# A change to a kernel

A Trainium2 kernel in raw Bass. Each change is traced through the code before it is run; then its result is given, and at the end why.

## The inputs

From the reference program:

~~~python
D_MODEL = 1024
BATCH = 1
SEQ = 1024
DEPTH = 2
N_MIXERS = 2
N_LRU_LAYERS = (DEPTH + N_MIXERS - 1) // N_MIXERS
N_ATTN_LAYERS = DEPTH // N_MIXERS
N_META = 16
GRID_W = 64
RMS_EPS = 1e-6
D_RNN = D_MODEL
LRU_BLOCKS = 8
LRU_BLOCK_W = D_RNN // LRU_BLOCKS
CONV_W = 4
CONV_PAD_LEFT = 2
LRU_C = 8.0
HEAD_DIM = 128
N_HEADS = D_MODEL // HEAD_DIM
N_KV_HEADS = 2
GQA_GROUP = N_HEADS // N_KV_HEADS
ROPE_AXIS_DIM = HEAD_DIM // 2
ROPE_PAIRS = ROPE_AXIS_DIM // 2
ROPE_THETA = 10000.0
Q_BLOCK = 128
QKV_DIM = (N_HEADS + 2 * N_KV_HEADS) * HEAD_DIM
D_FF = -(-(8 * D_MODEL) // (3 * 256)) * 256
kernel_name = "bidir_hybrid_rglru_axial_gqa_swiglu"
_drawn_inputs = setup_inputs
def setup_inputs(seed: int = 0) -> dict:
    key = jax.random.key(seed)
    ks = jax.random.split(key, 18)
    f32 = jnp.float32
    nrm = lambda k, shape, fan_in: jax.random.normal(k, shape, f32) * (fan_in ** -0.5)
    x = jax.random.normal(ks[0], (BATCH, SEQ, D_MODEL), f32)
    meta_tokens = jax.random.normal(ks[1], (N_META, D_MODEL), f32)
    norm_gains = 1.0 + 0.02 * jax.random.normal(ks[2], (DEPTH, 4, D_MODEL), f32)
    lru_w_in = nrm(ks[3], (N_LRU_LAYERS, D_MODEL, 2 * D_RNN), D_MODEL)
    lru_conv_w = nrm(ks[4], (N_LRU_LAYERS, CONV_W, D_RNN), CONV_W)
    lru_conv_b = 0.01 * jax.random.normal(ks[5], (N_LRU_LAYERS, D_RNN), f32)
    lru_gate_w = nrm(ks[6], (N_LRU_LAYERS, 2, 2, LRU_BLOCKS, LRU_BLOCK_W, LRU_BLOCK_W), LRU_BLOCK_W)
    lru_gate_b = 0.01 * jax.random.normal(ks[7], (N_LRU_LAYERS, 2, 2, D_RNN), f32)
    a_c = jax.random.uniform(ks[8], (N_LRU_LAYERS, 2, D_RNN), f32, 0.9, 0.999)
    s = a_c ** (1.0 / LRU_C)
    lru_lambda = jnp.log(s) - jnp.log1p(-s)
    lru_w_out = nrm(ks[9], (N_LRU_LAYERS, D_RNN, D_MODEL), D_RNN)
    attn_w_qkv = nrm(ks[10], (N_ATTN_LAYERS, D_MODEL, QKV_DIM), D_MODEL)
    attn_q_gain = 1.0 + 0.02 * jax.random.normal(ks[11], (N_ATTN_LAYERS, HEAD_DIM), f32)
    attn_k_gain = 1.0 + 0.02 * jax.random.normal(ks[12], (N_ATTN_LAYERS, HEAD_DIM), f32)
    attn_w_out = nrm(ks[13], (N_ATTN_LAYERS, N_HEADS * HEAD_DIM, D_MODEL), N_HEADS * HEAD_DIM)
    ffn_w_in = nrm(ks[14], (DEPTH, D_MODEL, 2 * D_FF), D_MODEL)
    ffn_w_out = nrm(ks[15], (DEPTH, D_FF, D_MODEL), D_FF)
    return {"x": x, "meta_tokens": meta_tokens, "norm_gains": norm_gains,
            "lru_w_in": lru_w_in, "lru_conv_w": lru_conv_w, "lru_conv_b": lru_conv_b,
            "lru_gate_w": lru_gate_w, "lru_gate_b": lru_gate_b, "lru_lambda": lru_lambda,
            "lru_w_out": lru_w_out, "attn_w_qkv": attn_w_qkv, "attn_q_gain": attn_q_gain,
            "attn_k_gain": attn_k_gain, "attn_w_out": attn_w_out,
            "ffn_w_in": ffn_w_in, "ffn_w_out": ffn_w_out}
def setup_inputs(seed=0):
    import zlib
    import numpy as np
    out = dict(_drawn_inputs(seed))
    spreads = {}
    factors = {'lru_gate_b': 8.0, 'attn_q_gain': 8.0, 'attn_k_gain': 8.0}
    for name, (base, spread) in spreads.items():
        noise = np.random.default_rng([zlib.crc32(name.encode()), seed]).standard_normal(out[name].shape)
        drawn = base * np.exp(spread * noise) if base else spread * noise
        out[name] = __import__('jax').numpy.asarray(drawn.astype(out[name].dtype))
    for name, factor in factors.items():
        out[name] = (out[name] * factor).astype(out[name].dtype)
    return out
~~~

## The kernel

This version passes the check below. Parts that the changes do not touch are left out, as marked.

~~~python
from contextlib import ExitStack, contextmanager
import numpy as np
import concourse.bass as bass
from concourse import mybir
ALU = mybir.AluOpType
ACT = mybir.ActivationFunctionType
AX_X = mybir.AxisListType.X
F32 = mybir.dt.float32
F32R = mybir.dt.float32r
P = 128
D_MODEL = 1024
F = D_MODEL // P
N_META, SEQ = 16, 1024
REAL = N_META + SEQ
CHUNKS = 3
CW = 348
TOKENS = CHUNKS * CW
PAD = TOKENS - REAL
# ... lines 19 to 22 left out
CONV_W, CONV_LEFT = 4, 2
HEADS, KV_HEADS = 8, 2
GROUP = HEADS // KV_HEADS
HEAD_DIM = 128
QT = 9
QW = TOKENS // QT
UNIT = 1024
WRING = 3
GAIN = 0
CONVW = GAIN + 2 * 4 * F
CONVB = CONVW + CONV_W * F
GATEB = CONVB + F
# ... lines 35 to 38 left out
U_LRU = 0
U_LRU_OUT = U_LRU + 3 * F
U_FFN0 = U_LRU_OUT + F
FFN_UNITS = 3 * FF
U_QKV = U_FFN0 + FFN_UNITS
U_ATT_OUT = U_QKV + HEADS + 2 * KV_HEADS
U_FFN1 = U_ATT_OUT + F
# ... lines 46 to 76 stand in the diff
    def after(self, name, i=0):
        return self.base + self.names.index(name) + 1 + len(self.names) * i
    def did(self, name, instruction):
        assert self.names[self.at % len(self.names)] == name, (name, self.names[self.at % len(self.names)])
        self.at += 1
        instruction.then_inc(self.sem, 1)
def trunk(nc, h0, params, rope, weights, out, spill):
    with ExitStack() as ctx:
        made = {}
        def sem(name):
            made[name] = ctx.enter_context(nc.semaphore(name))
            return made[name]
        def keep(name, shape, dt):
            return ctx.enter_context(nc.sbuf_tensor(name, shape, dt))
        @contextmanager
        def overlay():
            with ExitStack() as own:
                yield lambda name, shape, dt: own.enter_context(nc.sbuf_tensor(name, shape, dt))
        prm = keep("prm", [P, PARAMS], F32)
        ones = keep("ones", [P, P], F32)
        ident = keep("ident", [P, P], F32)
# ... lines 98 to 103 stand in the diff
        fr, rr = [], []
        for n in range(4):
            with overlay() as sb:
                fr.append(sb(f"region{n}", [P, F, TOKENS], F32))
# ... lines 108 to 120 left out
        with ExitStack() as att:
            vlo = att.enter_context(nc.sbuf_tensor("vlo", [P, QT, KV_HEADS * HEAD_DIM], F32R))
            with overlay() as sb:
                cossin = sb("cossin", [P, 2, TOKENS], F32)
                hg = sb("hg", [P, TOKENS], F32)
                hs = sb("hs", [P, TOKENS], F32)
                hsq = sb("hsq", [P, TOKENS], F32)
                hroot = sb("hroot", [P, CHUNKS, CW], F32)
# ... lines 129 to 134 stand in the diff
        banks = [ctx.enter_context(nc.psum_tensor(f"bank{s}", [P, 512], F32)) for s in range(2)]
        main_full = [sem(f"main_full{s}") for s in range(2)]
        main_free = [sem(f"main_free{s}") for s in range(2)]
        aux_full = [sem(f"aux_full{s}") for s in range(2)]
        aux_free = [sem(f"aux_free{s}") for s in range(2)]
# ... lines 140 to 147 left out
        sp_v = Steps(sem("sp_v"), [f"s{n}" for n in range(23)])
        sp_a = Steps(sem("sp_a"), ["exp"])
# ... lines 150 to 171 left out
            return (Steps(sem(f"{tag}_split_v"), ["lo"]), Steps(sem(f"{tag}_split_a"), ["hi"]),
                    Steps(sem(f"{tag}_v"), [f"sum{m}" for m in range(1, F)]),
                    Steps(sem(f"{tag}_a"), [f"copy{m}" for m in range(F)]))
        out_st = [out_steps("lo0"), out_steps("lo1")]
        def ffn_steps(tag):
            return (Steps(sem(f"{tag}_v"), ["lo_a", "lo_b"]), Steps(sem(f"{tag}_a"), ["hi_a", "hi_b"]),
                    Steps(sem(f"{tag}_sv"), [f"sum{m}" for m in range(1, F)]),
                    Steps(sem(f"{tag}_sa"), [f"sq{m}" for m in range(F)]), sem(f"{tag}_zero"))
# ... lines 180 to 182 left out
        for j in range(HN):
# ... lines 184 to 187 left out
            for jj in ([j - 1] if j else []):
                qkv_vn += [f"rec{jj}_{c}" for c in range(CHUNKS)] + [f"fin{jj}"]
                if jj >= HEADS:
                    qkv_vn += [f"dup{jj}", f"klo{jj}"]
            qkv_vn += [f"cos{j}", f"sin{j}", f"rope{j}"]
# ... lines 193 to 204 stand in the diff
        def over_f(tile):
            return tile.unsqueeze(1).broadcast_to([P, F, CW])
        def gain(layer, which, f):
            n = GAIN + (layer * 4 + which) * F + f
            return prm[:, n:n + 1]
        norms = [
            (A_T0, 0, None, 1, 2, None, (0, 0)),
            (A_T1, 3, 0, 1, 2, (0, 1), (0, 2)),
            (A_T2, 1, 0, 2, 3, (0, 3), (1, 0)),
            (A_T3, 0, 1, 2, 3, (1, 1), (1, 2)),
            (A_T4, 2, 1, None, None, (1, 3), None),
        ]
# ... lines 217 to 222 stand in the diff
            eng.dma_start(prm[:, :], params).then_inc(loaded, 16)
            for c in range(CHUNKS):
                eng.dma_start(fr[0][:, :, rows[c]], h0[:, :, rows[c]]).then_inc(loaded, 16)
            def load(n, i=None):
                slot, turn = ring(n, WRING, i, WRING)
                wait(eng, w_ready[slot], turn)
                which = n if i is None else n + i * WRING
                eng.dma_start(raw[:, slot, :], weights[which, :, :]).then_inc(raw_full[slot], 16)
# ... lines 231 to 237 left out
            t_v = t_steps[4][0]
            for c in range(CHUNKS):
                eng.wait_ge(t_v.sem, t_v.after(f"h{c}_{F - 1}"))
                eng.dma_start(out[:, :, rows[c]], fr[norms[4][1]][:, :, rows[c]]).then_inc(out_done, 16)
# ... lines 242 to 247 stand in the diff
            eng.wait_ge(const_ready, 3)
            nc.gpsimd.affine_select(out=ident[:, :], in_=ident[:, :], compare_op=ALU.not_equal, fill=1.0, base=0,
                                    pattern=[[-1, P]], channel_multiplier=1).then_inc(const_ready, 1)
            ahead = {(U_LRU + 2) % WRING: 1}
            def split(n, i=None):
                slot, turn = ring(n, WRING, i, WRING)
                first = isinstance(turn, int) and turn == 0
                wait(eng, raw_full[slot], 16 * (turn + 1))
                if not first:
                    wait(eng, w_free[slot], turn + ahead.get(slot, 0))
                eng.sem_inc(split_begun, 1)
                nc.gpsimd.tensor_scalar(whi[:, slot, :], raw[:, slot, :], 1.0, None, ALU.mult).then_inc(hi_done, 1)
                wait(eng, hi_done, n + 1 if i is None else n + i * WRING + 1)
                nc.gpsimd.tensor_tensor(wlo[:, slot, :], raw[:, slot, :], whi[:, slot, :].bitcast(F32),
                                        ALU.subtract).then_inc(w_ready[slot], 1)
            def units(a, b):
                turns = (b - a) // WRING
                if turns > 1:
                    with eng.Fori(0, turns) as i:
                        for n in range(WRING):
                            split(a + n, i)
                    a += turns * WRING
                for n in range(a, b):
                    split(n)
            def u_lo(t):
                v, a, g = t_steps[t]
                lo = rr[norms[t][4]]
                for c in range(CHUNKS):
# ... lines 276 to 283 stand in the diff
            units(at, UNITS)
        @block.tensor
        def _(eng):
            held = [(U_LRU + 2) % WRING]
            def mm(out_, lhs, rhs, start, stop):
                ins = nc.tensor.matmul(out_, lhs, rhs, start=start, stop=stop)
                return ins
            def free_held(ins):
                if held:
                    ins.then_inc(w_free[held.pop(0)], 1)
            def job(n, i, per, parts, chunk_ready=None, unit=None, unit_per=0, width=CW, after_k=None):
                slot, turn = main(n, i, per)
                wait(eng, main_free[slot], turn)
                if unit is not None:
                    for u in unit:
                        s, t = ring(u, WRING, i, unit_per)
                        wait(eng, w_ready[s], t + 1)
                for c in range(CHUNKS):
                    if chunk_ready is not None:
                        chunk_ready(c)
                    todo = parts(c)
                    for k, (sh, sl, mh, ml) in enumerate(todo):
                        if after_k is not None:
                            after_k(c, k)
                        dst = slots[slot][0:sh.shape[1], c, 0:width]
                        last = k == len(todo) - 1
                        a = mm(dst, sh, mh, k == 0, False)
                        if k == 0:
                            free_held(a)
                        b = mm(dst, sh, ml, False, False)
                        d = mm(dst, sl, mh, False, last)
                d.then_inc(main_full[slot], 1)
# ... lines 316 to 322 left out
            def norm(t):
                base, h, m, hi, lo, g1, g0 = norms[t]
                v, a, g = t_steps[t]
                if m is not None:
                    s = out_st[t // 2][2] if t in (1, 3) else ffn_st[t // 2 - 1][2]
                    eng.wait_ge(s.sem, s.after(f"sum{F - 1}"))
                    for c in range(CHUNKS):
                        b, turn = aux(base + c)
# ... lines 331 to 394 left out
            def head_sum(j):
                for c in range(CHUNKS):
                    b, turn = aux(A_QKV + j * CHUNKS + c)
# ... lines 398 to 408 left out
            for t in range(VJOBS):
                uv = [U_QKV + HN, U_QKV + HN + 1]
                def v_parts(c, t=t):
                    tok = slice((CHUNKS * t + c) * QW, (CHUNKS * t + c + 1) * QW)
                    parts = []
                    for k in range(F):
                        s = uv[k // 4] % WRING
                        col = slice((k % 4) * 256, (k % 4 + 1) * 256)
                        parts.append((rr[2][:, k, tok], rr[3][:, k, tok], whi[:, s, col], wlo[:, s, col]))
                    return parts
                job(J_QKV + HN + t, None, 0, v_parts, unit=uv, width=KV_HEADS * HEAD_DIM)
                if t == 0:
# ... lines 421 to 490 stand in the diff
            norm(4)
        @block.scalar
        def _(eng):
            act = nc.scalar.activation
            def full(n, i=None, per=0):
                s, t = main(n, i, per)
                eng.wait_ge(main_full[s], t + 1)
                return s
            def norm(t):
                base, h, m, hi, lo, g1, g0 = norms[t]
                v, a, g = t_steps[t]
                def sqrt(n, c):
                    b, turn = aux(n)
                    eng.wait_ge(aux_full[b], turn + 1)
                    act(root[:, c, :], banks[b][:, 0:CW], ACT.Sqrt, bias=eps[:, 0:1], scale=1.0 / D_MODEL).then_inc(aux_free[b], 1)
# ... lines 506 to 511 left out
                def sq(c):
# ... lines 513 to 516 left out
                    if c:
                        b, turn = aux(base + c - 1)
                        eng.wait_ge(aux_full[b], turn + 1)
                    a.did(f"sq{c}", act(squares[:, :, :], fr[h][:, :, rows[c]], ACT.Square))
                def high(c):
                    eng.wait_ge(v.sem, v.after(f"u{c}_{F - 1}"))
                    a.did(f"hi{c}", act(rr[hi][:, :, rows[c]], scaled[:, :, :], ACT.Copy))
# ... lines 524 to 541 left out
            with eng.Fori(0, F) as i:
# ... lines 543 to 545 left out
                _, t = main(J_LRU, i, 6)
                eng.wait_ge(main_free[s], t + 1)
                eng.wait_ge(v.sem, v.after("ix1", i) - len(lru_vn))
                a.did("tap0", act(xc[:, :], xpad[:, 0:TOKENS], ACT.Identity, bias=prm[:, bass.ds(i + CONVB, 1)],
                                  scale=prm[:, bass.ds(i + CONVW, 1)]))
# ... lines 551 to 555 left out
                for g in range(4):
                    s = full(J_LRU + 2 + g, i, 6)
                    act(chunked(rt[:, g, :]), slots[s][:, :, 0:CW], ACT.Sigmoid,
                        bias=prm[:, bass.ds(i + (GATEB + g * F), 1)]).then_inc(main_free[s], 1)
                for d in range(2):
                    s, t = main(J_LRU + 2 + 2 * d, i, 6)
                    eng.wait_ge(main_free[s], t + 1)
# ... lines 563 to 570 left out
                    a.did(f"root{d}", act(rt[:, 6 + d, :], rt[:, 6 + d, :], ACT.Sqrt))
            def mixer_out(layer):
                u0, j0, src, hi, lo, m, back = outs[layer]
                sv, sa, v, a = out_st[layer]
# ... lines 575 to 583 stand in the diff
                eng.wait_ge(h_spilled, 16 * (1 + 2 * layer))
                eng.dma_start(fr[back][:, :, :], spill).then_inc(h_back, 16)
                for n in range(F):
                    s = full(j0 + n)
                    a.did(f"copy{n}", act(chunked(fr[m][:, n, :]), slots[s][:, :, 0:CW], ACT.Copy))
                    if n > 1:
                        eng.wait_ge(v.sem, v.after(f"sum{n - 1}"))
                    act(chunked(sqtile[:, :] if n else sumsq[:, :]), slots[s][:, :, 0:CW], ACT.Square).then_inc(main_free[s], 1)
            def ffn(layer):
                u0, j0, hi, lo, mid, acc, back = ffns[layer]
                v, a, sv, sa, zero = ffn_st[layer]
                def silu(n, i, u_before):
                    s = full(j0 + n, i, 12)
                    if u_before is not None:
                        sb, tb = main(j0 + u_before, i, 12)
                        wait(eng, main_free[sb], tb + 1)
                    act(chunked(fr[mid][:, 4, :]), slots[s][:, :, 0:CW], ACT.Silu).then_inc(main_free[s], 1)
                def high(x, n, i):
                    s, t = main(j0 + n, i, 12)
                    eng.wait_ge(main_free[s], t + 1)
                    a.did(f"hi_{x}", act(rr[mid][:, 2 * (x == "b"), :], fr[mid][:, 5, :], ACT.Copy))
# ... lines 605 to 615 left out
                eng.dma_start(fr[back][:, :, :], spill).then_inc(h_back, 16)
                for f in range(F):
                    s, t = main(j0 + FFN_JOBS - F + f)
                    eng.wait_ge(main_free[s], t + 1)
                    if f > 1:
                        eng.wait_ge(sv.sem, sv.after(f"sum{f - 1}"))
# ... lines 622 to 625 left out
            norm(2)
            eng.wait_ge(t_steps[2][2].sem, t_steps[2][2].after("lo2"))
            eng.dma_start(cossin[:, :, :], rope).then_inc(tables_in, 16)
# ... lines 629 to 636 stand in the diff
                    eng.wait_ge(aux_full[b], turn + 1)
                    if j:
                        eng.wait_ge(v.sem, v.after(f"rec{j - 1}_{c}"))
                    act(hroot[:, c, :], banks[b][:, 0:CW], ACT.Sqrt, bias=eps[:, 0:1], scale=1.0 / HEAD_DIM).then_inc(aux_free[b], 1)
# ... lines 641 to 646 left out
            for j in range(HN):
# ... lines 648 to 656 left out
                act(chunked(hsq[:, :]), slots[s][:, :, 0:CW], ACT.Square).then_inc(main_free[s], 1)
                eng.wait_ge(a.sem, a.after(f"g{j}"))
                for q in range(4):
                    a.did(f"swap{j}_{q}", act(hs[32 * q:32 * q + 32, :], hg[32 * (q ^ 1):32 * (q ^ 1) + 32, :], ACT.Copy))
            v_high(0)
            head_roots(HN - 1)
# ... lines 663 to 708 stand in the diff
            norm(4)
        @block.vector
        def _(eng):
            vec = nc.vector
            def full(n, i=None, per=0):
                s, t = main(n, i, per)
                eng.wait_ge(main_full[s], t + 1)
                return s
# ... lines 717 to 739 left out
            def norm(t):
                base, h, m, hi, lo, g1, g0 = norms[t]
                v, a, g = t_steps[t]
                def recip(n, c, name):
                    b, turn = aux(n)
# ... lines 745 to 815 left out
                    eng.wait_ge(sa.sem, sa.after("hi", i))
                    sv.did("lo", vec.tensor_tensor(rr[lo][:, i, :], fr[src][:, i, :], rr[hi][:, i, :].bitcast(F32), ALU.subtract))
# ... lines 818 to 823 left out
            def ffn(layer):
                u0, j0, hi, lo, mid, acc, back = ffns[layer]
                v, a, sv, sa, zero = ffn_st[layer]
                vec.memset(fr[acc][:, :, :], 0.0).then_inc(zero, 1)
                def mult(n, i, split=None):
# ... lines 829 to 840 left out
                def add(n, f, i):
# ... lines 842 to 856 left out
                def square_sum(f):
                    eng.wait_ge(sa.sem, sa.after(f"sq{f}"))
                    if f > 1:
                        eng.wait_ge(sv.sem, sv.after(f"sum{f - 1}"))
# ... lines 861 to 867 left out
            norm(1)
            ffn(0)
            norm(2)
# ... lines 871 to 878 stand in the diff
            def head_norm(j):
                for c in range(CHUNKS):
                    b, turn = aux(A_QKV + j * CHUNKS + c)
# ... lines 882 to 888 stand in the diff
                if j >= HEADS:
                    eng.wait_ge(v.sem, v.after(f"fin{j}"))
                    v.did(f"dup{j}", vec.tensor_copy(kf[:, REAL:TOKENS], kf[:, 0:PAD]))
# ... lines 892 to 894 left out
            def v_low(t):
                s = full(J_QKV + HN + t)
                eng.wait_ge(a.sem, a.after(f"v{t}"))
                vec.tensor_tensor(vlo[0:QW, 3 * t:3 * t + 3, :], slots[s][0:QW, :, 0:256],
                                  vhi[0:QW, 3 * t:3 * t + 3, :].bitcast(F32), ALU.subtract).then_inc(main_free[s], 1)
            for j in range(HN):
# ... lines 901 to 904 left out
                v.did(f"sin{j}", vec.tensor_tensor(hs[:, :], hs[:, :], cossin[:, 1, :], ALU.mult))
                eng.wait_ge(v.sem, v.after(f"sin{j}"))
                v.did(f"rope{j}", vec.tensor_tensor(head_row(j), hg[:, :], hs[:, :], ALU.add))
            v_low(0)
# ... lines 909 to 963 stand in the diff
            norm(4)
def unit_of(w, c0, cols=P):
    k = w.shape[0] // P
    return w[:, c0:c0 + cols].reshape(k, P, cols).transpose(1, 0, 2).reshape(P, k * cols)
def lay_out_weights(lru_w_in, lru_gate_w, lru_w_out, attn_w_qkv, attn_w_out, ffn_w_in, ffn_w_out):
    units = []
# ... lines 970 to 973 left out
        units.append(np.concatenate([g, g], axis=1))
    units += [unit_of(lru_w_out[0], n * P) for n in range(F)]
    def ffn(layer):
# ... lines 977 to 979 left out
        got = up(0) + up(1)
# ... lines 981 to 992 left out
def rope_tables():
# ... lines 994 to 1001 left out
    for axis in range(2):
        for half in range(2):
            at = axis * 64 + half * 32
# ... lines 1005 to 1013 left out
    cols = [a["norm_gains"].reshape(8 * F, P), a["lru_conv_w"].reshape(CONV_W * F, P), a["lru_conv_b"].reshape(F, P),
            a["lru_gate_b"].reshape(4 * F, P), a["lru_lambda"].reshape(2 * F, P), a["attn_q_gain"].reshape(1, P),
            a["attn_k_gain"].reshape(1, P)]
# ... lines 1017 to 1026 left out
    got = np.asarray(r.results[0]["out_dram"])
    return np.ascontiguousarray(got.transpose(2, 1, 0).reshape(TOKENS, D_MODEL)[N_META:REAL])[None]
~~~

## The check

Each version is built for the chip and then run in the instruction-level simulator with its race detector on. The run must end, and the outputs must be finite and agree with the reference within bounds. A version can fail by a data race, a semaphore race, a deadlock, NaN or inf, wrong values, a read of memory that it has not written, or a refusal by the build. The simulator fills memory that was never written with NaN and refuses most reads of bytes that still belong to an earlier tile.

## Change 1, to the kernel above

~~~diff
--- before.py
+++ after.py
@@ -46,31 +46,41 @@
 UNITS = U_FFN1 + FFN_UNITS
 FFN_JOBS = 2 * FF + (FF // 2) * F
 VJOBS = QT // 3
-J_LRU = 0
+J_LRU = 2
 J_LRU_OUT = J_LRU + 6 * F
 J_FFN0 = J_LRU_OUT + F
 J_QKV = J_FFN0 + FFN_JOBS
 J_ATT = J_QKV + HEADS + KV_HEADS + VJOBS
 J_ATT_OUT = J_ATT + QT * HEADS
 J_FFN1 = J_ATT_OUT + F
-ATT_AUX = HEADS * 3 + KV_HEADS
 A_T0 = 0
 A_T1 = A_T0 + CHUNKS
 A_T2 = A_T1 + 2 * CHUNKS
 A_QKV = A_T2 + 2 * CHUNKS
-A_ATT = A_QKV + (HEADS + KV_HEADS) * CHUNKS
-A_T3 = A_ATT + QT * ATT_AUX
+A_T3 = A_QKV + (HEADS + KV_HEADS) * CHUNKS
 A_T4 = A_T3 + 2 * CHUNKS
+TURNED = HEADS * CHUNKS + KV_HEADS
+BEFORE = ((A_T3 + 1) // 2, A_T3 // 2)
 def ring(n, size, i=None, per=0):
     assert per % size == 0
     return n % size, n // size + (0 if i is None else i * (per // size))
 def main(n, i=None, per=0):
     return ring(n, 2, i, per)
-def aux(n, i=None, per=0):
-    return ring(n, 2, i, per)
+def aux(n):
+    bank, turn = ring(n, 2)
+    return bank, turn + (0 if n < A_T3 else QT * (KV_HEADS if bank else TURNED))
+def turned(k, i):
+    skipped = not (isinstance(i, int) and i == 0 and k < SUMS_AFTER[1])
+    return BEFORE[0] + k + TURNED * i - skipped
+def summed(kv, i):
+    return BEFORE[1] + kv + KV_HEADS * i
 def wait(eng, sem, value):
     if not isinstance(value, int) or value > 0:
         eng.wait_ge(sem, value)
+def turned_unit(u, t):
+    return CHUNKS * u + t + (u > 1) + (u > 5)
+SUMS_AFTER = {1: CHUNKS * 2, 5: CHUNKS * 6 + 1}
+VALUES_AT = {0: ([], [], [0, 1]), 1: ([], [2], [3]), 2: ([4], [5], []), 3: ([6], [7], [8])}
 class Steps:
     def __init__(self, sem, names, base=0):
         self.sem, self.names, self.base, self.at = sem, list(names), base, 0
@@ -98,6 +108,7 @@
         eps = keep("eps", [P, 1], F32)
         sp = keep("softplus", [P, 6, 2 * F], F32)
         stat = keep("stat", [P, 2, 8], F32)
+        rsum = keep("rsum", [P, HEADS, 1], F32)
         raw = keep("raw", [P, WRING, UNIT], F32)
         whi = keep("whi", [P, WRING, UNIT], F32R)
         wlo = keep("wlo", [P, WRING, UNIT], F32R)
@@ -129,6 +140,8 @@
                 hrstd = sb("hrstd", [P, CHUNKS, CW], F32)
             with overlay() as sb:
                 prob = sb("prob", [P, 2, TOKENS], F32)
+                turn_f = sb("turn_f", [P, 2, CHUNKS, CW], F32)
+                recips = sb("recips", [P, GROUP * QW], F32)
                 qsh = sb("qsh", [P, HEADS, QW], F32R)
                 qsl = sb("qsl", [P, HEADS, QW], F32R)
         slots = [ctx.enter_context(nc.psum_tensor(f"slot{s}", [P, CHUNKS, 512], F32)) for s in range(2)]
@@ -193,12 +206,45 @@
         qkv_an += ["v0", f"khi{HN - 1}", "v1", "v2"]
         qkv_vn += [f"rec{HN - 1}_{c}" for c in range(CHUNKS)] + [f"fin{HN - 1}", f"dup{HN - 1}", f"klo{HN - 1}"]
         qkv_a, qkv_v = Steps(sem("qkv_a"), qkv_an), Steps(sem("qkv_v"), qkv_vn)
-        att_a = Steps(sem("att_a"), [f"{n}{u}" for u in range(HEADS) for n in ("e", "qh", "hi0_", "hi1_", "hi2_")], base=2)
-        att_v = Steps(sem("att_v"), [f"{n}{u}" for u in range(HEADS) for n in ("mx", "neg", "ql", "sum", "rcp", "scale")],
-                      base=7 + 6 * HEADS)
-        end_a = Steps(sem("att_end_a"), [f"{n}{u}" for u in range(HEADS) for n in ("e", "hi0_", "hi1_", "hi2_")
-                                         if n != "e" or u < HEADS - 1])
-        end_v = Steps(sem("att_end_v"), [f"{n}{u}" for u in range(HEADS - 1) for n in ("mx", "neg", "sum", "rcp", "scale")])
+        def att_steps(tag, names, last):
+            got = []
+            for u in range(HEADS):
+                for n in names:
+                    ahead = {"mx": 2, "e": 1, "sum": 1, "rcp": 1}.get(n.rstrip("_").rstrip("012") if n[0] == "e" else n, 0)
+                    if last and (n in ("qh", "ql") or u + ahead >= HEADS):
+                        continue
+                    got.append(f"{n}{u}")
+            return Steps(sem(tag), got)
+        A_NAMES = ("qh", "e0_", "e1_")
+        V_NAMES = ("hi0_", "hi1_", "ql", "mx", "hi2_", "sum", "rcp")
+        G_NAMES = ("lo0_", "lo1_", "lo2_")
+        att_a, end_a = att_steps("att_a", A_NAMES, False), att_steps("att_end_a", A_NAMES, True)
+        att_v, end_v = att_steps("att_v", V_NAMES, False), att_steps("att_end_v", V_NAMES, True)
+        att_g = att_steps("att_g", G_NAMES, False)
+        first_a = Steps(sem("att_first_a"), ["qh", "e0", "e1"])
+        first_v = Steps(sem("att_first_v"), ["ql", "pad", "mx0", "sum0", "rcp0", "mx1"])
+        def is_last(i):
+            return isinstance(i, int) and i == QT - 1
+        def max_done(k, i):
+            if isinstance(i, int) and i == 0 and k < 2:
+                return first_v.sem, first_v.after(f"mx{k}")
+            if k < 2:
+                return att_v.sem, att_v.after(f"mx{k + 6}", i - 1)
+            st = end_v if is_last(i) else att_v
+            return st.sem, st.after(f"mx{k - 2}", 0 if is_last(i) else i)
+        def recip_done(k, i):
+            if isinstance(i, int) and i == 0 and k < 1:
+                return first_v.sem, first_v.after("rcp0")
+            if k < 1:
+                return att_v.sem, att_v.after("rcp7", i - 1)
+            st = end_v if is_last(i) else att_v
+            return st.sem, st.after(f"rcp{k - 1}", 0 if is_last(i) else i)
+        def slice_done(k, i):
+            if k >= HEADS:
+                return att_v.sem, att_v.after(f"ql{k - HEADS}", i)
+            if isinstance(i, int) and i == 0:
+                return first_v.sem, first_v.after("ql")
+            return att_v.sem, att_v.after(f"ql{k}", i - 1)
         rows = [slice(c * CW, (c + 1) * CW) for c in range(CHUNKS)]
         def chunked(tile):
             return tile.rearrange("p (c w) -> p c w", c=CHUNKS)
@@ -217,6 +263,11 @@
         ffns = [(U_FFN0, J_FFN0, 1, 2, 3, 0, 1), (U_FFN1, J_FFN1, 2, 3, 0, 1, 2)]
         outs = [(U_LRU_OUT, J_LRU_OUT, 3, 1, 2, 0, 3), (U_ATT_OUT, J_ATT_OUT, 0, 2, 3, 1, 0)]
         SP_BASE = {1: 0, 2: 1, 3: 2}
+        def flat(region):
+            return region[:, :, :].rearrange("p f t -> p (f t)")
+        vhi = flat(rr[1])[:, 4 * TOKENS:4 * TOKENS + QT * 256].rearrange("p (k d) -> p k d", k=QT)
+        PT = [[flat(rr[r])[:, kv * QT * GROUP * QW:(kv + 1) * QT * GROUP * QW]
+               .rearrange("p (k h q) -> p k h q", k=QT, h=GROUP) for r in (2, 3)] for kv in range(KV_HEADS)]
         block = ctx.enter_context(nc.Block())
         @block.sync
         def _(eng):
@@ -242,6 +293,9 @@
             eng.wait_ge(out_done, 16 * CHUNKS)
         @block.gpsimd
         def _(eng):
+            for s in range(2):
+                eng.sem_inc(main_full[s], 1)
+                eng.sem_inc(main_free[s], 1)
             nc.gpsimd.memset(ones[:, :], 1.0).then_inc(const_ready, 1)
             nc.gpsimd.memset(eps[:, :], EPS).then_inc(const_ready, 1)
             nc.gpsimd.memset(ident[:, :], 0.0).then_inc(const_ready, 1)
@@ -276,8 +330,24 @@
                     eng.wait_ge(a.sem, a.after(f"hi{c}"))
                     g.did(f"lo{c}", nc.gpsimd.tensor_tensor(
                         lo[:, :, rows[c]], scaled[:, :, :], rr[norms[t][3]][:, :, rows[c]].bitcast(F32), ALU.subtract))
+            def attention_lo():
+                def tile_steps(i):
+                    for u in range(HEADS):
+                        for t in range(CHUNKS):
+                            st = end_v if is_last(i) else att_v
+                            eng.wait_ge(st.sem, st.after(f"hi{t}_{u}", 0 if is_last(i) else i))
+                            hi, lo = (PT[u // GROUP][x][0:QW, 3 * t:3 * t + 3, u % GROUP, :] for x in range(2))
+                            att_g.did(f"lo{t}_{u}", nc.gpsimd.tensor_tensor(
+                                lo, turn_f[0:QW, u % 2, t, :].rearrange("p (k q) -> p k q", k=3), hi.bitcast(F32), ALU.subtract))
+                with eng.Fori(0, QT - 1) as i:
+                    tile_steps(i)
+                tile_steps(QT - 1)
             at = 0
             for t, until in ((0, U_LRU + 3), (1, U_FFN0 + 2), (2, U_QKV + 1), (3, U_FFN1 + 2)):
+                if t == 3:
+                    units(at, U_ATT_OUT + 1)
+                    at = U_ATT_OUT + 1
+                    attention_lo()
                 units(at, until)
                 at = until
                 u_lo(t)
@@ -421,70 +491,75 @@
                     head_squares_ready(HN - 1)
                     head_sum(HN - 1)
             release(*uv)
-            KH = lambda kv: (rr[1][:, kv, :], rr[1][:, 2 + kv, :])
-            flat1 = rr[1][:, :, :].rearrange("p f t -> p (f t)")
-            vhi = flat1[:, 4 * TOKENS:4 * TOKENS + QT * 256].rearrange("p (k d) -> p k d", k=QT)
-            PT = [[rr[r][:, :, :].rearrange("p f t -> p (f t)")[:, kv * QT * GROUP * QW:(kv + 1) * QT * GROUP * QW]
-                   .rearrange("p (k h q) -> p k h q", k=QT, h=GROUP) for r in (2, 3)] for kv in range(KV_HEADS)]
-            def scores(u, i):
-                wait(eng, att_v.sem, slice_ready(u, i))
-                kh, kl = KH((u % HEADS) // GROUP)
-                job(J_ATT + u, i, HEADS, lambda c: [(qsh[:, u % HEADS, :], qsl[:, u % HEADS, :], kh[:, rows[c]], kl[:, rows[c]])])
-            def slice_ready(u, i):
-                if u < HEADS:
-                    return 1 if i is None else att_v.after(f"ql{u}", i) - len(att_v.names)
-                return att_v.after(f"ql{u - HEADS}", i)
-            def transposes(u, i):
-                if u == 0:
-                    wait(eng, att_v.sem, att_v.base + len(att_v.names) * i)
-                elif isinstance(i, int):
-                    wait(eng, end_v.sem, end_v.after(f"scale{u - 1}"))
-                else:
-                    wait(eng, att_v.sem, att_v.after(f"scale{u - 1}", i))
-                for t in range(CHUNKS):
-                    b, turn = aux(A_ATT + 3 * u + t + (u > 4), i, ATT_AUX)
-                    wait(eng, aux_free[b], turn)
-                    for k in range(3):
-                        kt = 3 * t + k
-                        ins = nc.tensor.transpose(banks[b][0:QW, k * QW:(k + 1) * QW],
-                                                  prob[0:QW, u % 2, kt * QW:(kt + 1) * QW], ident[0:QW, 0:QW])
-                    ins.then_inc(aux_full[b], 1)
-            def values(kv, i):
-                n = A_ATT + (15 if kv == 0 else 25)
-                last = A_ATT + (11 if kv == 0 else 24)
-                for d in (0, 1):
-                    b, turn = aux(last - d, i, ATT_AUX)
-                    wait(eng, aux_free[b], turn + 1)
-                b, turn = aux(n, i, ATT_AUX)
-                wait(eng, aux_free[b], turn)
-                hi, lo = PT[kv]
-                cols = slice(kv * HEAD_DIM, (kv + 1) * HEAD_DIM)
-                for kt in range(QT):
-                    dst = banks[b][:, 0:GROUP * QW]
-                    mh = hi[0:QW, kt, :, :].rearrange("p h q -> p (h q)")
-                    ml = lo[0:QW, kt, :, :].rearrange("p h q -> p (h q)")
+            def scores(k, c, i):
+                slot, turn = main(J_ATT + k, i, HEADS) if not isinstance(i, int) else main(J_ATT + k + HEADS * i)
+                if c == 0:
+                    eng.wait_ge(*slice_done(k, i))
+                    wait(eng, main_free[slot], turn)
+                u = k % HEADS
+                kv = u // GROUP
+                dst = slots[slot][0:QW, c, 0:CW]
+                kh, kl = rr[1][:, kv, rows[c]], rr[1][:, KV_HEADS + kv, rows[c]]
+                free_held(mm(dst, qsh[:, u, :], kh, True, False))
+                mm(dst, qsh[:, u, :], kl, False, False)
+                ins = mm(dst, qsl[:, u, :], kh, False, True)
+                if c == CHUNKS - 1:
+                    ins.then_inc(main_full[slot], 1)
+            def transposes(u, t, i):
+                if t == 0:
+                    slot, turn = main(J_ATT + u, i, HEADS) if not isinstance(i, int) else main(J_ATT + u + HEADS * i)
+                    eng.wait_ge(main_free[slot], turn + 1)
+                turn = turned(turned_unit(u, t), i)
+                eng.wait_ge(aux_free[0], turn)
+                for k in range(3):
+                    kt = 3 * t + k
+                    ins = nc.tensor.transpose(banks[0][0:QW, k * QW:(k + 1) * QW],
+                                              prob[0:QW, u % 2, kt * QW:(kt + 1) * QW], ident[0:QW, 0:QW])
+                ins.then_inc(aux_full[0], 1)
+            def sums(kv, k, i, of):
+                eng.wait_ge(aux_free[0], turned(k, i))
+                for h in range(GROUP):
+                    eng.wait_ge(*recip_done(kv * GROUP + h, of))
+                    ins = nc.tensor.transpose(banks[0][:, h * QW:(h + 1) * QW],
+                                              rsum[0:QW, kv * GROUP + h, :].broadcast_to([QW, P]), ident[0:QW, 0:QW])
+                ins.then_inc(aux_full[0], 1)
+            def values(kv, kts, i):
+                for kt in kts:
+                    if kt == 0:
+                        eng.wait_ge(aux_free[1], summed(kv, i))
+                    eng.wait_ge(att_g.sem, att_g.after(f"lo{kt // 3}_{(kv + 1) * GROUP - 1}", i))
+                    dst = banks[1][:, 0:GROUP * QW]
+                    cols = slice(kv * HEAD_DIM, (kv + 1) * HEAD_DIM)
+                    mh, ml = (PT[kv][x][0:QW, kt, :, :].rearrange("p h q -> p (h q)") for x in range(2))
                     mm(dst, vhi[0:QW, kt, cols], mh, kt == 0, False)
                     mm(dst, vhi[0:QW, kt, cols], ml, False, False)
                     ins = mm(dst, vlo[0:QW, kt, cols], mh, False, kt == QT - 1)
-                ins.then_inc(aux_full[b], 1)
-            def tile_steps(i, ahead):
+                    if kt == QT - 1:
+                        ins.then_inc(aux_full[1], 1)
+            def tile_steps(i, first=False, last=False):
                 for u in range(HEADS):
-                    if u + 2 < HEADS or ahead:
-                        scores(u + 2, i)
-                    transposes(u, i)
-                    if u == 4:
-                        values(0, i)
-                values(1, i)
+                    kv, of = (0, i) if u >= GROUP else (1, i - 1)
+                    for t in range(CHUNKS):
+                        if u + 2 < HEADS or not last:
+                            scores(u + 2, t, i)
+                        transposes(u, t, i)
+                        if of is not i and first:
+                            continue
+                        values(kv, VALUES_AT[u % GROUP][t], of)
+                    if u in SUMS_AFTER and not (first and u == 1):
+                        sums(kv, SUMS_AFTER[u], i, of)
             eng.wait_ge(qkv_v.sem, qkv_v.after(f"klo{HN - 1}"))
             for u in range(2):
-                eng.wait_ge(att_v.sem, 1)
-                kh, kl = KH(0)
-                job(J_ATT + u, None, 0, lambda c: [(qsh[:, u, :], qsl[:, u, :], kh[:, rows[c]], kl[:, rows[c]])])
+                for c in range(CHUNKS):
+                    scores(u, c, 0)
             s, t = main(J_QKV + HN + VJOBS - 1)
             eng.wait_ge(main_free[s], t + 1)
-            with eng.Fori(0, QT - 1) as i:
-                tile_steps(i, True)
-            tile_steps(QT - 1, False)
+            tile_steps(0, first=True)
+            with eng.Fori(1, QT - 1) as i:
+                tile_steps(i)
+            tile_steps(QT - 1, last=True)
+            values(1, range(QT), QT - 1)
+            sums(1, TURNED, QT - 1, QT - 1)
             mixer_out(1)
             norm(3)
             ffn(1, 3)
@@ -575,9 +650,7 @@
                 if layer == 0:
                     eng.wait_ge(lru_v.sem, lru_v.after("z", F - 1))
                 else:
-                    for n in (15, 25):
-                        b, turn = aux(A_ATT + n + (QT - 1) * ATT_AUX)
-                        eng.wait_ge(aux_free[b], turn + 1)
+                    eng.wait_ge(aux_free[1], summed(1, QT - 1) + 1)
                 with eng.Fori(0, F) as i:
                     sa.did("hi", act(rr[hi][:, i, :], fr[src][:, i, :], ACT.Copy))
                 eng.wait_ge(sv.sem, F)
@@ -629,8 +702,6 @@
             eng.wait_ge(h_spilled, 16 * 3)
             a, v = qkv_a, qkv_v
             kf = fr[1][:, :, :].rearrange("p f t -> p (f t)")[:, 4 * TOKENS + QT * 256:5 * TOKENS + QT * 256]
-            flat1 = rr[1][:, :, :].rearrange("p f t -> p (f t)")
-            vhi = flat1[:, 4 * TOKENS:4 * TOKENS + QT * 256].rearrange("p (k d) -> p k d", k=QT)
             def head_roots(j):
                 for c in range(CHUNKS):
                     b, turn = aux(A_QKV + j * CHUNKS + c)
@@ -663,46 +734,50 @@
             k_high(HN - 1)
             v_high(1)
             v_high(2)
-            a, v = att_a, att_v
-            eng.wait_ge(qkv_v.sem, qkv_v.after(f"fin{HEADS - 1}"))
             eng.wait_ge(qkv_v.sem, qkv_v.after(f"klo{HN - 1}"))
-            act(qsh[:, :, :], fr[0][:, :, 0:QW], ACT.Copy).then_inc(a.sem, 1)
-            PT = [[rr[r][:, :, :].rearrange("p f t -> p (f t)")[:, kv * QT * GROUP * QW:(kv + 1) * QT * GROUP * QW]
-                   .rearrange("p (k h q) -> p k h q", k=QT, h=GROUP) for r in (2, 3)] for kv in range(KV_HEADS)]
-            def exps(u, i, neg, mark):
-                s, _ = main(J_ATT + u, i, HEADS)
-                b = u % 2
-                eng.wait_ge(*neg)
-                mark(act(chunked2(prob, b), slots[s][0:QW, 0:2, 0:CW], ACT.Exp, bias=stat[0:QW, b, 1:2],
-                         accum_out=stat[0:QW, b, 2:3]))
-                act(prob[0:QW, b, 2 * CW:REAL], slots[s][0:QW, 2, 0:CW - PAD], ACT.Exp, bias=stat[0:QW, b, 1:2],
-                    accum_out=stat[0:QW, b, 3:4]).then_inc(main_free[s], 1)
-            def chunked2(tile, b):
-                return tile[0:QW, b, 0:2 * CW].rearrange("p (c w) -> p c w", c=2)
-            def out_rows(kv, n, i):
-                b, turn = aux(A_ATT + n, i, ATT_AUX)
-                eng.wait_ge(aux_full[b], turn + 1)
-                dst = fr[0][:, kv * GROUP:(kv + 1) * GROUP, bass.ds(i * QW, QW)]
-                act(dst, banks[b][:, 0:GROUP * QW].rearrange("p (h q) -> p h q", h=GROUP), ACT.Copy).then_inc(aux_free[b], 1)
-            def tile_steps(i, ahead):
-                a, v, turn_ = (att_a, att_v, i) if ahead else (end_a, end_v, 0)
+            first_a.did("qh", act(qsh[:, :, :], fr[0][:, :, 0:QW], ACT.Copy))
+            def exp(k, c, i, did):
+                slot, _ = main(J_ATT + k, i, HEADS) if not isinstance(i, int) else main(J_ATT + k + HEADS * i)
+                b = k % 2
+                w = CW if c < CHUNKS - 1 else CW - PAD
+                if c == 0:
+                    eng.wait_ge(*max_done(k, i))
+                ins = act(prob[0:QW, b, c * CW:c * CW + w], slots[slot][0:QW, c, 0:w], ACT.Exp, bias=stat[0:QW, b, 0:1],
+                          scale=-1.0, accum_out=stat[0:QW, b, 1 + c:2 + c])
+                if c == CHUNKS - 1:
+                    ins.then_inc(main_free[slot], 1)
+                else:
+                    did(ins)
+            def tile_steps(i, first=False, last=False):
+                a = end_a if last else att_a
                 for u in range(HEADS):
-                    if u + 1 < HEADS or ahead:
-                        exps(u + 1, i, (v.sem, v.after(f"neg{u}", turn_)), lambda x, u=u: a.did(f"e{u}", x))
-                    if ahead:
+                    if not last:
                         a.did(f"qh{u}", act(qsh[:, u, :], fr[0][:, u, bass.ds(i * QW + QW, QW)], ACT.Copy))
-                    if u == 5:
-                        out_rows(0, 15, i)
                     for t in range(CHUNKS):
-                        b, turn = aux(A_ATT + 3 * u + t + (u > 4), i, ATT_AUX)
-                        eng.wait_ge(aux_full[b], turn + 1)
-                        a.did(f"hi{t}_{u}", act(PT[u // GROUP][0][0:QW, 3 * t:3 * t + 3, u % GROUP, :],
-                                                banks[b][0:QW, 0:CW].rearrange("p (k q) -> p k q", k=3), ACT.Copy))
-                out_rows(1, 25, i)
-            exps(0, None, (v.sem, len(v.names) + 4), lambda x: x.then_inc(a.sem, 1))
-            with eng.Fori(0, QT - 1) as i:
-                tile_steps(i, True)
-            tile_steps(QT - 1, False)
+                        if u + 1 < HEADS or not last:
+                            exp(u + 1, t, i, lambda ins: a.did(f"e{t}_{u}", ins))
+                        turn = turned(turned_unit(u, t), i)
+                        eng.wait_ge(aux_full[0], turn + 1)
+                        if t == 0 and not (first and u < 2):
+                            eng.wait_ge(att_g.sem, att_g.after(f"lo2_{(u - 2) % HEADS}", i if u >= 2 else i - 1))
+                        act(turn_f[0:QW, u % 2, t, :], banks[0][0:QW, 0:CW], ACT.Copy).then_inc(aux_free[0], 1)
+                    if u in SUMS_AFTER and not (first and u == 1):
+                        sums(SUMS_AFTER[u], i, u == 5 and first)
+            def sums(k, i, none_before):
+                eng.wait_ge(aux_full[0], turned(k, i) + 1)
+                if not none_before:
+                    kv, of = (1, i - 1) if k == SUMS_AFTER[5] else (0, i - 1)
+                    if k == TURNED:
+                        kv, of = 0, i
+                    eng.wait_ge(aux_free[1], summed(kv, of) + 1)
+                act(recips[:, :], banks[0][:, 0:GROUP * QW], ACT.Copy).then_inc(aux_free[0], 1)
+            for c in range(CHUNKS):
+                exp(0, c, 0, lambda ins: first_a.did(f"e{c}", ins))
+            tile_steps(0, first=True)
+            with eng.Fori(1, QT - 1) as i:
+                tile_steps(i)
+            tile_steps(QT - 1, last=True)
+            sums(TURNED, QT - 1, False)
             mixer_out(1)
             norm(3)
             ffn(1)
@@ -871,8 +946,6 @@
             a, v = qkv_a, qkv_v
             eng.wait_ge(tables_in, 16)
             eng.wait_ge(h_spilled, 16 * 3)
-            flat1 = rr[1][:, :, :].rearrange("p f t -> p (f t)")
-            vhi = flat1[:, 4 * TOKENS:4 * TOKENS + QT * 256].rearrange("p (k d) -> p k d", k=QT)
             kf = fr[1][:, :, :].rearrange("p f t -> p (f t)")[:, 4 * TOKENS + QT * 256:5 * TOKENS + QT * 256]
             def head_row(j):
                 return fr[0][:, j, :] if j < HEADS else kf
@@ -882,7 +955,7 @@
                     eng.wait_ge(aux_free[b], turn + 1)
                     v.did(f"rec{j}_{c}", vec.reciprocal(hrstd[:, c, :], hroot[:, c, :]))
                 eng.wait_ge(v.sem, v.after(f"rec{j}_{CHUNKS - 1}"))
-                scale = HEAD_DIM ** -0.5 if j < HEADS else 1.0
+                scale = -HEAD_DIM ** -0.5 if j < HEADS else 1.0
                 row = head_row(j)
                 v.did(f"fin{j}", vec.scalar_tensor_tensor(out=chunked(row), in0=chunked(row), scalar=scale, in1=hrstd[:, :, :],
                                                           op0=ALU.mult, op1=ALU.mult))
@@ -909,55 +982,60 @@
             head_norm(HN - 1)
             v_low(1)
             v_low(2)
-            a, v = att_a, att_v
-            PT = [[rr[r][:, :, :].rearrange("p f t -> p (f t)")[:, kv * QT * GROUP * QW:(kv + 1) * QT * GROUP * QW]
-                   .rearrange("p (k h q) -> p k h q", k=QT, h=GROUP) for r in (2, 3)] for kv in range(KV_HEADS)]
-            eng.wait_ge(a.sem, 1)
-            vec.tensor_tensor(qsl[:, :, :], fr[0][:, :, 0:QW], qsh[:, :, :].bitcast(F32), ALU.subtract).then_inc(v.sem, 1)
-            vec.memset(prob[:, :, REAL:TOKENS], 0.0).then_inc(v.sem, 1 + len(v.names))
-            def row_max(u, i, mark1, wait1, mark2, sem=v.sem):
-                s = full(J_ATT + u, i, HEADS)
-                b = u % 2
-                mark1(vec.tensor_reduce(stat[0:QW, b, 0:1], slots[s][0:QW, :, 0:CW], mybir.AxisListType.XY, ALU.max))
-                eng.wait_ge(sem, wait1)
-                mark2(vec.tensor_scalar(stat[0:QW, b, 1:2], stat[0:QW, b, 0:1], -1.0, None, ALU.mult))
-            def normalise(u, i, marks, waits, sem=v.sem):
-                s, t = main(J_ATT + u, i, HEADS)
-                b = u % 2
-                eng.wait_ge(main_free[s], t + 1)
-                marks[0](vec.tensor_tensor(stat[0:QW, b, 4:5], stat[0:QW, b, 2:3], stat[0:QW, b, 3:4], ALU.add))
-                eng.wait_ge(sem, waits[0])
-                marks[1](vec.reciprocal(stat[0:QW, b, 5:6], stat[0:QW, b, 4:5]))
-                eng.wait_ge(sem, waits[1])
-                marks[2](vec.tensor_scalar(prob[0:QW, b, 0:REAL], prob[0:QW, b, 0:REAL], stat[0:QW, b, 5:6], None, ALU.mult))
-            inc = lambda x: x.then_inc(v.sem, 1)
-            ahead_of = len(v.names)
-            row_max(0, None, inc, ahead_of + 3, inc)
-            normalise(0, None, (inc, inc, inc), (ahead_of + 5, ahead_of + 6))
-            def tile_steps(i, ahead):
-                a, v, turn_ = (att_a, att_v, i) if ahead else (end_a, end_v, 0)
+            eng.wait_ge(first_a.sem, 1)
+            first_v.did("ql", vec.tensor_tensor(qsl[:, :, :], fr[0][:, :, 0:QW], qsh[:, :, :].bitcast(F32), ALU.subtract))
+            first_v.did("pad", vec.memset(prob[:, :, REAL:TOKENS], 0.0))
+            def row_max(k, i, did):
+                slot, turn = main(J_ATT + k, i, HEADS) if not isinstance(i, int) else main(J_ATT + k + HEADS * i)
+                eng.wait_ge(main_full[slot], turn + 1)
+                if not (isinstance(i, int) and i == 0 and k < 2):
+                    eng.wait_ge(main_free[slot], turn)
+                did(vec.tensor_reduce(stat[0:QW, k % 2, 0:1], slots[slot][0:QW, :, 0:CW], mybir.AxisListType.XY, ALU.min))
+            def row_sum(k, i, st, names, turn_):
+                slot, turn = main(J_ATT + k, i, HEADS) if not isinstance(i, int) else main(J_ATT + k + HEADS * i)
+                b = k % 2
+                eng.wait_ge(main_free[slot], turn + 1)
+                st.did(names[0], vec.tensor_reduce(stat[0:QW, b, 4:5], stat[0:QW, b, 1:4], AX_X, ALU.add))
+                eng.wait_ge(st.sem, st.after(names[0], turn_))
+                st.did(names[1], vec.reciprocal(rsum[0:QW, k % HEADS, :], stat[0:QW, b, 4:5]))
+            def outputs(kv, of):
+                eng.wait_ge(aux_full[1], summed(kv, of) + 1)
+                k, i = (SUMS_AFTER[5], of) if kv == 0 else (SUMS_AFTER[1], of + 1) if not is_last(of) else (TURNED, of)
+                eng.wait_ge(aux_free[0], turned(k, i) + 1)
+                dst = fr[0][:, kv * GROUP:(kv + 1) * GROUP, bass.ds(of * QW, QW)]
+                vec.tensor_tensor(dst, banks[1][:, 0:GROUP * QW].rearrange("p (h q) -> p h q", h=GROUP),
+                                  recips[:, :].rearrange("p (h q) -> p h q", h=GROUP), ALU.mult).then_inc(aux_free[1], 1)
+            def tile_steps(i, first=False, last=False):
+                st, turn_ = (end_v, 0) if last else (att_v, i)
                 for u in range(HEADS):
-                    more = u + 1 < HEADS or ahead
-                    if more:
-                        row_max(u + 1, i, lambda x: v.did(f"mx{u}", x), v.after(f"mx{u}", turn_),
-                                lambda x: v.did(f"neg{u}", x), v.sem)
-                    if ahead:
-                        eng.wait_ge(a.sem, a.after(f"qh{u}", i))
-                        v.did(f"ql{u}", vec.tensor_tensor(qsl[:, u, :], fr[0][:, u, bass.ds(i * QW + QW, QW)],
-                                                          qsh[:, u, :].bitcast(F32), ALU.subtract))
-                    if more:
-                        normalise(u + 1, i, [lambda x, n=n: v.did(f"{n}{u}", x) for n in ("sum", "rcp", "scale")],
-                                  (v.after(f"sum{u}", turn_), v.after(f"rcp{u}", turn_)), v.sem)
-                    for t in range(CHUNKS):
-                        b, turn = aux(A_ATT + 3 * u + t + (u > 4), i, ATT_AUX)
-                        eng.wait_ge(a.sem, a.after(f"hi{t}_{u}", turn_))
-                        src = banks[b][0:QW, 0:CW].rearrange("p (k q) -> p k q", k=3)
-                        vec.tensor_tensor(PT[u // GROUP][1][0:QW, 3 * t:3 * t + 3, u % GROUP, :], src,
-                                          PT[u // GROUP][0][0:QW, 3 * t:3 * t + 3, u % GROUP, :].bitcast(F32),
-                                          ALU.subtract).then_inc(aux_free[b], 1)
-            with eng.Fori(0, QT - 1) as i:
-                tile_steps(i, True)
-            tile_steps(QT - 1, False)
+                    if u == 0 and not first:
+                        outputs(0, i - 1)
+                    if u == GROUP and not first:
+                        outputs(1, i - 1)
+                    def high(t):
+                        eng.wait_ge(aux_free[0], turned(turned_unit(u, t), i) + 1)
+                        st.did(f"hi{t}_{u}", vec.tensor_copy(PT[u // GROUP][0][0:QW, 3 * t:3 * t + 3, u % GROUP, :],
+                                                             turn_f[0:QW, u % 2, t, :].rearrange("p (k q) -> p k q", k=3)))
+                    high(0)
+                    high(1)
+                    if not last:
+                        eng.wait_ge(att_a.sem, att_a.after(f"qh{u}", i))
+                        st.did(f"ql{u}", vec.tensor_tensor(qsl[:, u, :], fr[0][:, u, bass.ds(i * QW + QW, QW)],
+                                                           qsh[:, u, :].bitcast(F32), ALU.subtract))
+                    if u + 2 < HEADS or not last:
+                        row_max(u + 2, i, lambda ins: st.did(f"mx{u}", ins))
+                    high(2)
+                    if u + 1 < HEADS or not last:
+                        row_sum(u + 1, i, st, (f"sum{u}", f"rcp{u}"), turn_)
+            row_max(0, 0, lambda ins: first_v.did("mx0", ins))
+            row_sum(0, 0, first_v, ("sum0", "rcp0"), 0)
+            row_max(1, 0, lambda ins: first_v.did("mx1", ins))
+            tile_steps(0, first=True)
+            with eng.Fori(1, QT - 1) as i:
+                tile_steps(i)
+            tile_steps(QT - 1, last=True)
+            outputs(0, QT - 1)
+            outputs(1, QT - 1)
             mixer_out(1)
             norm(3)
             ffn(1)
~~~

### Trace

1. Hunks in order.
 - Constants: `J_LRU = 2`, `A_T3` now directly after QKV, new `aux`, `turned`, `summed`, `turned_unit`, `SUMS_AFTER`, `VALUES_AT`.
 - SBUF: `rsum` kept; `turn_f` and `recips` join the attention overlay.
 - Semaphores: `att_a/att_v/end_a/end_v` renamed steps, new `att_g`, `first_a`, `first_v`.
 - Shared `vhi` and `PT` views.
 - gpsimd: initial `sem_inc` on `main_full`/`main_free`; `attention_lo`, with the units around it split.
 - PE: scores per chunk, transposes in bank 0, `sums` in bank 0, values in bank 1, kv 1 delayed by one tile.
 - ACT: three exps per head with scale -1, copies of bank 0 to `turn_f`, `sums` to `recips`, a new mixer wait.
 - DVE: negative q scale, min, row sums, high parts, outputs times `recips`.

2. Job turns. The first job is 2, so slot 0 turn 1, and PE waits `main_free[0] >= 1`. gpsimd raises `main_full[s]` before `main_free[s]`, so PE's own increment of `main_full` comes after the initial one, and a reader's wait for 2 needs both. No wait can be met by the wrong increment. LRU_OUT=50, FFN0=58, QKV=190, ATT=203, last attention job 203+7+64=274, ATT_OUT=275. The count is continuous.

3. Bank 0 turns. A_QKV=15, `A_T3`=45, BEFORE=(23,22), TURNED=26. Tile 0: k=0..5 give 23..28; the k=6 sum is skipped; k=7 gives 29; k=25 gives 47. Tile 1, k=0: 23+26-1=48. Final sum k=26, i=8: 256. `aux(46)` gives 23+234=257. `turned_unit`: (1,2)=5, (2,0)=7, (5,2)=18, (6,0)=20, (7,2)=25, with sums at 6 and 19. It fits.

4. Bank 1 turns. `summed(0,0)`=22, `summed(1,8)`=39; ACT's mixer waits for 40; `aux(45)` gives 22+18=40. Agreed.

5. Step names. DVE issues hi0, hi1, ql, mx, hi2, sum, rcp, which is `V_NAMES`. In the last tile mx exists for u<6 and sum/rcp for u<7, as the `ahead` filter leaves. The exp names strip to "e", ahead 1: `end_a` holds e0,e1 for u<7. `first_v` is issued ql, pad, mx0, sum0, rcp0, mx1. The assertion in `did` holds. Loop trips are 1..7, with 0 and 8 peeled.

6. Space. Attention overlay: 8352+8352+1856+3712+3712=25984 bytes; the QKV overlay beside it is 8352+5*4176=29232, so the maximum is unchanged there. Only `rsum`'s 32 bytes are new. The visible sum is about 211068 against about 208 KiB; some tensors are in lines left out, so the full total cannot be formed.

7. Does the moved aliasing race? `qsh` now lies over hsq/hroot, `qsl` over hroot/hrstd, `turn_f` over hg/hs. ACT waits for `klo{HN-1}`, after rope, rec and fin on DVE. hsq's last PE read precedes the aux_full that ACT's roots waited for. DVE writes `qsl` after `first_a` 1. All old readers are finished.

8. Is the pad of `prob` written before PE reads it? PE's slice wait needs only ql, 1. But `transposes(0,0,0)` waits for `main_free` of job 0, raised after an exp that waited for mx0 (3), above pad (2). For half 1 the chain is mx1. That settles the first read.

9. Arithmetic. Scores are negated; the minimum is minus the maximum; exp(-s' + min s') is exp(s - max). Padding columns duplicate keys 0..3, and their probabilities stay zero. The exps cover 348, 348 and 344 columns. The three sums are at stat 1..3, reduced to 4 and inverted into `rsum`. The transpose of a broadcast [116,128] gives [128,116] with 1/sum per query in every row; four fill 464 of 512 columns.

10. stat reuse. `row_max(k)` overwrites column 0 after `main_free >= turn`, so exp(k-2) is finished. exp(k) overwrites columns 1..3 after mx(k), which DVE issues after sum and rcp of k-2. At k=1 in a later tile it waits for mx7 of i-1, i.e. `row_max(9)`: the right one.

11. `rsum` reuse. `rcp7` of tile i writes row 0 for i+1. PE's kv 0 sums follow u=5, before its scores(8) at u=6, whose completion DVE needs through exp(8). Row 4 is rewritten at DVE step 3, depending on scores(4), issued at PE step 2 after the u=1 sum. Both reads are earlier.

12. `turn_f`. ACT at u, t=0 waits for `lo2_{u-2}`, and gpsimd had waited for every hi of that head, so both readers are past. For u=0,1 it uses lo2_6, lo2_7 of i-1. DVE waits for `turned+1`, ACT's copy; PE reuses bank 0 on the same semaphore. DVE no longer reads bank 0.

13. PT. DVE overwrites PT[0] in tile i only after `outputs(0,i-1)` waited on `aux_full[1]`; PT[1] at u=4 after `outputs(1,i-1)`. values waits for lo of heads 3 or 7. The first kt of each group has start, and bank 1 is free by `summed`. PT spans 2*4176=8352 elements, exactly one region.

14. q slices. ACT's `qh{u}` overwrites head u after exp(u), which followed mx(u) and hence the full scores. `qsl` likewise follows row_max. The outputs write tile i-1 columns while slices read i+1; no overlap.

15. `recips`. ACT at k=6 waits for the output of (0,i-1), at k=19 for (1,i-1), at the end for (0,8). DVE reads after turned+1 for the matching k: 19, 6 of of+1, or 26. No overwrite is early.

16. Deadlock? PE's u=0 t=2 value wait needs `outputs(0,i-1)`, which needs only tile i-1's PE work. At u=4 t=2 it needs `outputs(1,i-1)`, fed by values ending at u=3. ACT's exp(u+1) needs mx from DVE step u-1, reached after bank-0 copies 0 and 1 of head u-1 and scores(u+1), all earlier in ACT's and PE's order. DVE's row_sum needs ACT's exp of the same step. At the end: values, final sum, outputs(1,8). Every arrow points backwards.

17. gpsimd units: 99..110 is 12 splits in 4 turns, then attention, then 111..119. Attention consumes no unit; ring slots held by 108 and 109 are released by score matmuls. Unit 110 needs 107, used by the last k head. No line shown waits on `split_begun`; a waiter could only be in lines left out.

18. Operands. gpsimd touches only SBUF; outputs has one PSUM and one SBUF input; matmuls stay in one bank and the first clears that bank's `has_written` bits, as the Trainium skill's PSUM page asks of an accumulation group. ACT's third exp alone raises `main_free`; the same skill's TensorE page gives ScalarE a strict FIFO, so the earlier two are behind it.

19. Weighing. No fault found. The riskiest new access is DVE's and gpsimd's shared use of `turn_f` against ACT's rewrite, closed by the `att_g` wait on `lo2_{(u - 2) % HEADS}`. What remains is hidden lines relying on old job numbers and the 32 bytes. The forecast is a pass.

Verdict before the run: it passes the check (chance of passing: 84 in 100).

### Result

The version passed the check.

## Why change 1 passed

A near version deadlocked:

~~~text
DeadlockException: Deadlock detected!
simulate(): machine quiescent with 39 timeline(s) still parked — deadlock:
  core 0 I-322: parked on SemWait { wait: SyncWait { sync_type: semaphore, id: 164, ant_name: Some("att_v"), wait_mode: sem_ge_reg, wait_value: None, wait_reg: Some("Pool_tmp_319") }, receive_overhead_ns: 35 }
  core 0 I-3532: parked on SemWait { wait: SyncWait { sync_type: semaphore, id: 106, ant_name: Some("aux_free0"), wait_mode: sem_ge_imm, wait_value: Some(30), wait_reg: None }, receive_overhead_ns: 29 }
~~~

From that version to this one:

~~~diff
--- before.py
+++ after.py
@@ -71,5 +71,6 @@
     return bank, turn + (0 if n < A_T3 else QT * (KV_HEADS if bank else TURNED))
 def turned(k, i):
-    return BEFORE[0] + k + TURNED * i
+    skipped = not (isinstance(i, int) and i == 0 and k < SUMS_AFTER[1])
+    return BEFORE[0] + k + TURNED * i - skipped
 def summed(kv, i):
     return BEFORE[1] + kv + KV_HEADS * i
~~~

The place that could most easily have broken is the count on bank 0's semaphores across the peeled first tile. Every bank-0 turn must equal the number of releases before it. Tile 0 starts at 23 (`BEFORE[0]`) and runs k = 0..5, six releases, which leaves `aux_free[0]` at 29. Its k = 6 sum is never issued: `if u in SUMS_AFTER and not (first and u == 1)`. The next use, `transposes(2, 0, 0)`, has k = 7. The line `return BEFORE[0] + k + TURNED * i - skipped` gives 29, already reached, and takes 1 from every later turn.

The near version returns 30 there. Its message shows a wait on `aux_free0` with immediate 30. Of the printed waits, only PE's for k = 7 asks for that value, so the parked instruction is likely that one. The transpose that would lead to another release stands behind it. The other parked wait, on `att_v` with register `Pool_tmp_319`, fits gpsimd in its `Fori` waiting, likely, for `hi0_2`, which DVE cannot produce without that transpose.

At the end the counts meet: the final sum's turn is 256 and `aux(46)` expects 257. The rule, that a waited turn must count only increments really issued, comes from the code, and the message confirms it.

On a chip. No chip run of this version is shown, and a pass in the simulator leaves that open.

The trace in hindsight. The forecast was right. Step 3 decided it: it noticed "the k=6 sum is skipped", gave k = 7 the turn 29, and checked the far end, 256 against 257. Step 5 is false for one engine: "Loop trips are 1..7, with 0 and 8 peeled" holds for PE, ACT and DVE, while gpsimd loops with `eng.Fori(0, QT - 1)`, trips 0..7, and peels only 8. No conclusion hung on that. Step 6's total needs `PARAMS`, and step 17's release of units 108 and 109 rests on left-out lines. The pass settles the doubts over space and old job numbers for the build and this run. Step 19 ranked `turn_f` riskiest; the near version shows the bank-0 count was at least as fragile.

To carry over. When a peeled first trip omits a use of a ring-counted PSUM bank, recount the semaphore turn of the next use and of the first use after the loop, and check that the formula counts only the uses really issued.
